# A change to a kernel

A Trainium2 kernel in Tile. Each change is traced through the code before it is run; then its result is given, and at the end why.

## The inputs

From the reference program:

~~~python
D_MODEL = 1024
BATCH = 1
SEQ = 256
DEPTH = 2
F32 = jnp.float32
GRID_W = 64
CTX_LEN = 256
EPS = 1e-6
LRU_WIDTH = D_MODEL // 2
LRU_BLOCKS = 8
LRU_BLOCK = LRU_WIDTH // LRU_BLOCKS
LRU_C = 8.0
CONV_W = 4
CONV_PAD = (2, 1)
GLA_HEADS = 4
GLA_DK = 64
GLA_DV = 128
GLA_KEY = GLA_HEADS * GLA_DK
GLA_VAL = GLA_HEADS * GLA_DV
GLA_RANK = 16
GLA_TAU = 16.0
GLA_CHUNK = 64
MIX_WIDTH = LRU_WIDTH + GLA_VAL
EVEN_SPLITS = (LRU_WIDTH, LRU_WIDTH, GLA_KEY, GLA_KEY, GLA_VAL, GLA_VAL, GLA_RANK, GLA_RANK)
EVEN_IN = sum(EVEN_SPLITS)
ATT_HEADS = 8
KV_HEADS = 2
Q_PER_KV = ATT_HEADS // KV_HEADS
HEAD_DIM = 128
ROPE_THETA = 10000.0
Q_BLOCK = 128
QKV_SPLITS = (ATT_HEADS * HEAD_DIM, KV_HEADS * HEAD_DIM, KV_HEADS * HEAD_DIM)
QKV_WIDTH = sum(QKV_SPLITS)
N_GROUPS = 4
EXPERTS_PER_GROUP = 4
N_EXPERTS = N_GROUPS * EXPERTS_PER_GROUP
EXPERT_HIDDEN = 512
TOP_K = 2
kernel_name = "hybrid_rglru_gla_gqa_hmoe_dit"
~~~

The reference program's inputs, by name, type and shape:

~~~text
x: float32 [1, 256, 1024]
c: float32 [1, 1024]
ctx: float32 [1, 256, 1024]
c_ctx: float32 [1024]
norm1: float32 [2, 1024]
norm2: float32 [2, 1024]
w_ada: float32 [2, 1024, 6144]
b_ada: float32 [2, 6144]
ev_w_in: float32 [1, 1024, 2592]
ev_conv_w: float32 [1, 4, 512]
ev_conv_b: float32 [1, 512]
ev_lru_wa: float32 [1, 2, 8, 64, 64]
ev_lru_ba: float32 [1, 2, 512]
ev_lru_wi: float32 [1, 2, 8, 64, 64]
ev_lru_bi: float32 [1, 2, 512]
ev_lru_lam: float32 [1, 2, 512]
ev_gla_wg: float32 [1, 2, 16, 256]
ev_gla_bg: float32 [1, 2, 256]
ev_gla_norm: float32 [1, 128]
ev_w_out: float32 [1, 1024, 1024]
od_w_qkv: float32 [1, 1024, 1536]
od_q_norm: float32 [1, 128]
od_k_norm: float32 [1, 128]
od_w_o: float32 [1, 1024, 1024]
moe_wg: float32 [2, 1024, 4]
moe_bg: float32 [2, 4]
moe_we: float32 [2, 1024, 16]
moe_be: float32 [2, 16]
moe_w1: float32 [2, 16, 1024, 512]
moe_w3: float32 [2, 16, 1024, 512]
moe_w2: float32 [2, 16, 512, 1024]
~~~

## The kernel

This version passes the check below. Parts that the changes do not touch are left out, as marked.

~~~python
from contextlib import ExitStack
import numpy as np
import concourse.bass as bass
import concourse.tile as tile
from concourse import mybir
from concourse._compat import with_exitstack
from concourse.masks import make_identity
F32 = mybir.dt.float32
F32R = mybir.dt.float32r
BF16 = mybir.dt.bfloat16
I32 = mybir.dt.int32
AF = mybir.ActivationFunctionType
ALU = mybir.AluOpType
AX = mybir.AxisListType
PSUM = bass.MemoryType.PSUM
DRAM = bass.MemoryType.DRAM
P = 128
D = 1024
KD = D // P
NTOK = 512
EPS = 1e-6
NE = 16
FAR = 16384.0
HEADS = 4
CH = 64
GELU_C = 0.7978845608028654
ADA_PER = 2
ADA_GAP = 8
N_TMP0 = 6
N_WIDE = 8
N_TMP1 = 21
N_ACC = 4
N_RAW = 4
N_SPLIT = 4
@with_exitstack
def backbone(ctx, tc, I, out, dbg=None):
    nc = tc.nc
    act, dve, pool, pe, sp = nc.scalar, nc.vector, nc.gpsimd, nc.tensor, nc.sync
    const = ctx.enter_context(tc.tile_pool(name="const", bufs=1))
    rt = ctx.enter_context(tc.tile_pool(name="rt", bufs=1))
    raw_p = ctx.enter_context(tc.tile_pool(name="raw", bufs=N_RAW))
    split_p = ctx.enter_context(tc.tile_pool(name="split", bufs=N_SPLIT))
    acc_p = ctx.enter_context(tc.tile_pool(name="acc", bufs=N_ACC, space=PSUM))
    aux_p = ctx.enter_context(tc.tile_pool(name="aux", bufs=3, space=PSUM))
    ada_p = ctx.enter_context(tc.tile_pool(name="ada", bufs=1, space=PSUM))
    dram = ctx.enter_context(tc.tile_pool(name="dram", bufs=1, space=DRAM))
    def D_(name, ap):
        if dbg is not None:
            dbg(name, ap)
    def acc():
        return acc_p.tile([P, 512], F32, tag="acc", name="acc")
    def aux():
        return aux_p.tile([P, 512], F32, tag="aux", name="aux")
    order, where = [], {}
    slots = [(raw_p, "raw")] * N_RAW
    def plan(key, src):
        where[key] = len(order)
        order.append((key, src))
    def plan_unit(name, w, b):
        for h in range(2):
            plan((name, b, h), w[b, :, h * 2048:(h + 1) * 2048])
    def ada_src(l, j, k):
        return I["w_ada"][l].rearrange("(p k) n -> p k n", k=KD)[:, k, j * 2048:(j + 1) * 2048]
    loaded = {}
    state = {"next": 0, "turn": 0}
    def feed(key):
        i = where[key]
        while state["next"] < min(len(order), i + len(slots)):
            k, src = order[state["next"]]
            pl, tag = slots[state["turn"] % len(slots)]
            r = pl.tile([P, 2048], F32, tag=tag, name="raw")
            sp.dma_start(r, src)
            loaded[k] = r
            state["next"] += 1
            state["turn"] += 1
        return loaded.pop(key)
    ada_left = [(l, j, k) for l in range(2) for j in range(3) for k in range(KD)]
    for _ in range(KD):
        plan(("ada", *ada_left[0]), ada_src(*ada_left.pop(0)))
    a_plan = []
    for n, b in enumerate((0, 1, 2, 3, 4)):
        for h in range(2):
            plan(("w_in", b, h), I["w_in"][b, :, h * 2048:(h + 1) * 2048])
# ... lines 84 to 88 left out
    def plan_ada(n):
        for a in ada_left[:n]:
            plan(("ada", *a), ada_src(*a))
        del ada_left[:n]
    plan_ada(ADA_GAP)
    def w13(n, l, e, h):
        w = I[("w1", "w3")[n]][l, e].rearrange("(p k) n -> p (k n)", k=KD)
        plan((n, l, e, h), w[:, h * 2048:(h + 1) * 2048])
    def w2_(l, e, h):
        w = I["w2"][l, e].rearrange("(p k) n -> p (k n)", k=4)
        plan((2, l, e, h), w[:, h * 2048:(h + 1) * 2048])
# ... lines 100 to 120 left out
    ident = const.tile([P, P], F32, name="ident")
    make_identity(nc, ident)
    cv = const.tile([P, KD, 2], F32, name="cv")
    sp.dma_start(cv, I["cvec"])
    n1c = const.tile([P, 2, KD], F32, name="n1c")
    sp.dma_start(n1c, I["n1c"])
    mod = [const.tile([P, 512], F32, name=f"mod{l}") for l in range(2)]
    for l in range(2):
        sp.dma_start(mod[l], I["bada"][l])
    cT = const.tile([P, KD, 42], F32, name="cT")
    pool.memset(cT, 0.0)
    ce = const.tile([P, KD, 2], F32, name="ce")
# ... lines 133 to 136 left out
    half_neg = const.tile([P, 16], F32, name="half_neg")
    pool.memset(half_neg, -0.5)
    def rsqrt(dst, ssum, n, scale):
        v = const.tile([P, n], F32, tag="rs_v", name="rs_v", bufs=3)
        dve.tensor_scalar(v, ssum, scale, EPS, op0=ALU.mult, op1=ALU.add)
        rsqrt_of(dst, v, n)
    def rsqrt_of(dst, v, n):
        t = const.tile([P, n], F32, tag="rs_t", name="rs_t", bufs=3)
        pool.tensor_tensor(dst, v, half_neg[:, 0:n], op=ALU.pow)
        dve.tensor_tensor(t, dst, dst, op=ALU.mult)
        dve.scalar_tensor_tensor(t, t, -0.5, v, op0=ALU.mult, op1=ALU.mult)
        dve.scalar_tensor_tensor(dst, t, 1.5, dst, op0=ALU.add, op1=ALU.mult)
    ada_ps = {}
    def ada_step(l, j, k):
        if k == 0:
            ada_ps["ps"] = ada_p.tile([P, 512], F32, tag="ada", name="ada")
        ps, b = ada_ps["ps"], 3 * l + j
        r = feed(("ada", l, j, k))
        for c in range(4):
            pe.matmul(ps[32 * c:32 * c + 32, :], cT[:, k, 10 - 2 * b:42 - 2 * b], r[:, c * 512:(c + 1) * 512],
                      start=(k == 0), stop=(k == KD - 1))
        if k == KD - 1:
            dve.tensor_tensor(mod[l], ps, mod[l], op=ALU.add)
    ada_todo = [(l, j, k) for l in range(2) for j in range(3) for k in range(KD)]
    def ada_go(n):
        for _ in range(min(n, len(ada_todo))):
            ada_step(*ada_todo.pop(0))
    def ada_cols(l):
        ps = aux()
        for q in range(4):
            pe.transpose(ps[:, q * P:(q + 1) * P], mod[l][:, q * P:(q + 1) * P], ident)
        v = ps.rearrange("p (q c r) -> p q c r", q=4, c=4)
        r0 = 6 * l
        A1 = const.tile([P, KD, 2], F32, name=f"A1{l}")
        B1 = const.tile([P, KD, 2], F32, name=f"B1{l}")
# ... lines 172 to 176 left out
        return A1, B1
    def rows(alloc, i, b, m, c, row_alloc=None):
        t = alloc("modc")
        pool.dma_start(t.rearrange("(c r) n -> c r n", r=32)[c:c + 2, 0, :],
                       m.rearrange("(c r) n -> c r n", r=32)[c:c + 2, 2 * b + i, :])
        out_ = []
        for h in range(2):
            r = (row_alloc or alloc)("row")
            pool.partition_broadcast(r, t[32 * (c + h):32 * (c + h) + 1, :])
            out_.append(r)
        return out_
    def carve(wide):
        left = []
        def take(name):
            if not left:
                w = wide(name)
                left.extend(w[:, m, :] for m in range(4))
            return left.pop(0)
        return take
    def scale2(alloc, l):
        n2 = alloc("n2")
        sp.dma_start(n2, I["n2rows"][l])
        dve.scalar_tensor_tensor(n2, mod[l], 1.0, n2, op0=ALU.add, op1=ALU.mult)
        return n2
    def split(src, on_act=True):
        hi = split_p.tile([P, 1024], F32R, tag="hi", name="whi")
        lo = split_p.tile([P, 1024], F32R, tag="lo", name="wlo")
        with tc.high_priority():
            if on_act:
                act.activation(hi, src, AF.Copy)
            else:
                dve.tensor_copy(hi, src)
            dve.tensor_tensor(lo, src, hi.bitcast(F32), op=ALU.subtract)
        return hi, lo
    def mm3(ps, a, b, first, last):
        pe.matmul(ps, a[0], b[0], start=first, stop=False)
        pe.matmul(ps, a[0], b[1], start=False, stop=False)
        pe.matmul(ps, a[1], b[0], start=False, stop=last)
    def unit_cols(name, b, hT, done, tokens_still, tiles=range(4), halves=(0, 1), after=None, on_act=True,
                  by_tile=False):
        hh, hl = hT
        pss = {m: acc() for m in tiles}
        for n, h in enumerate(halves):
            raw = feed((name, b, h))
            if by_tile and n == 1:
                parts = [split(raw[:, q * 1024:(q + 1) * 1024], on_act) for q in range(2)]
                for m in tiles:
                    for q, (wh, wl) in enumerate(parts):
                        for kk in range(2):
                            k = 4 * h + 2 * q + kk
                            tok = slice(m * P, (m + 1) * P)
                            w = [x[:, kk * 512:(kk + 1) * 512] for x in (wh, wl)]
                            mm3(pss[m], (hh[:, k, tok], hl[:, k, tok]), w, False, q + kk == 2)
                    done(m, pss[m])
                continue
            for q in range(2):
                wh, wl = split(raw[:, q * 1024:(q + 1) * 1024], on_act)
                for m in tiles:
                    for kk in range(2):
                        k = 4 * h + 2 * q + kk
                        first, last = n + q + kk == 0, n + q + kk == 3
                        tok = slice(m * P, (m + 1) * P)
                        if tokens_still:
                            w = [x[:, kk * 512:(kk + 1) * 512] for x in (wh, wl)]
                            mm3(pss[m], (hh[:, k, tok], hl[:, k, tok]), w, first, last)
                        else:
                            w = [x[:, kk * 512 + m * P:kk * 512 + (m + 1) * P] for x in (wh, wl)]
                            mm3(pss[m], w, (hh[:, k, :], hl[:, k, :]), first, last)
                    if n + q == 2:
                        done(m, pss[m])
            if after:
                after()
    xres = const.tile([P, 4, D], F32, name="xres")
    def norm_T(l, hp, wide):
        ss = const.tile([P, 4], F32, name=f"ss1{l}")
        rs = const.tile([P, 4], F32, name=f"rs1{l}")
        hhi = hp.tile([P, KD, NTOK], F32R, tag="hhi", name="hhi")
        hlo = hp.tile([P, KD, NTOK], F32R, tag="hlo", name="hlo")
        for t in range(4):
            jk = split_p.tile([P, D], F32R, tag="hi", name="jk")
            act.activation(jk, xres[:, t, :], AF.Square, accum_out=ss[:, t:t + 1])
            rsqrt(rs[:, t:t + 1], ss[:, t:t + 1], 1, 1.0 / D)
        xn = []
        for t in range(4):
            x = xres[:, t, :] if l == 0 else hp.tile([P, D], F32, tag="x4", name=f"xn{t}", bufs=4)
            dve.tensor_scalar(x, xres[:, t, :], rs[:, t:t + 1], None, op0=ALU.mult)
            xn.append(x)
        xts = []
# ... lines 265 to 273 left out
        if l == 0:
            ada_go(KD)
        A1, B1 = ada_cols(l)
        for k, xt in enumerate(xts):
            for i, sl in ((1, slice(0, 256)), (0, slice(256, 512))):
                dve.tensor_scalar(xt[:, sl], xt[:, sl], A1[:, k, i:i + 1], B1[:, k, i:i + 1],
                                  op0=ALU.mult, op1=ALU.add)
# ... lines 281 to 283 left out
    rwt = rt.tile([P, 2, KD, 20], F32, name="rwt")
    rbt = rt.tile([P, 2, 20], F32, name="rbt")
    pri = rt.tile([P, 4], F32, name="pri")
    tri = rt.tile([P, 2, P], BF16, name="tri")
    iota = rt.tile([P, P], F32, name="iota")
    tid = rt.tile([P, 4], F32, name="tid")
    def load_router():
        sp.dma_start(rwt, I["rw"])
        sp.dma_start(rbt, I["rb"])
        sp.dma_start(pri, I["pri"])
        sp.dma_start(iota, I["iota"])
        sp.dma_start(tid, I["tid"])
        pool.memset(tri, 1.0)
        pool.affine_select(tri[:, 0, :], tri[:, 0, :], pattern=[[1, P]], compare_op=ALU.is_gt, fill=0.0,
                           base=0, channel_multiplier=-1)
    h2d = {l: dram.tile([(4, 2)[l] * P, D], F32, name=f"h2d{l}") for l in range(2)}
    yd = {l: dram.tile([2 * (4, 2)[l] * P, D], F32, name=f"yd{l}") for l in range(2)}
    class Route:
        pass
    ssq = rt.tile([P, 4, 2], F32, name="ssq")
    def square(t, n):
        jk = split_p.tile([P, D], F32R, tag="hi", name="jk")
        act.activation(jk[:, 0:512], xres[:, t, n * 512:(n + 1) * 512], AF.Square, accum_out=ssq[:, t, n:n + 1])
        if n == 0:
            dve.tensor_scalar(ssq[:, t, 0:1], ssq[:, t, 0:1], 1.0 / D, EPS, op0=ALU.mult, op1=ALU.add)
        else:
            dve.scalar_tensor_tensor(ssq[:, t, 1:2], ssq[:, t, 1:2], 1.0 / D, ssq[:, t, 0:1],
                                     op0=ALU.mult, op1=ALU.add)
    def mod2(l, wide, tmp, streams):
        n2 = scale2(tmp, l)
        A2, B2 = {}, {}
        cut = carve(wide)
        for i in streams:
            A2[i] = rows(tmp, i, 3 * l + 2, n2, 0, cut)
        for i in streams:
            B2[i] = rows(tmp, i, 3 * l + 1, mod[l], 2, cut)
        return A2, B2
    def route(l, NT, tmp, stream, h2_of, AB):
        R = Route()
        t0 = 4 - NT
        A2, B2 = AB
        pl = ada_p.tile([P, 512], F32, tag="ada", name="pl") if l else acc()
        R.h2 = {}
        def tile_(t):
            i = stream(t)
            x = xres[:, t0 + t, :]
            rs = rt.tile([P, 1], F32, tag=f"r2{t}", name="r2")
            rsqrt_of(rs, ssq[:, t0 + t, 1:2], 1)
            h2 = R.h2[t] = h2_of(t)
            hv = h2.rearrange("q (k p) -> q p k", k=KD)
            for n in range(2):
                a = tmp("xa2")
                dve.scalar_tensor_tensor(a, x[:, n * 512:(n + 1) * 512], rs, A2[i][n], op0=ALU.mult, op1=ALU.mult)
                dve.tensor_tensor(hv[:, n * 64:(n + 1) * 64, :], a.rearrange("q (p k) -> q p k", k=KD),
                                  B2[i][n].rearrange("q (p k) -> q p k", k=KD), op=ALU.add)
            if l == 0:
                sp.dma_start(h2d[l][t * P:(t + 1) * P, :], h2)
            for hf in range(2):
                ps = aux()
                for kk in range(4):
                    k = 4 * hf + kk
                    pe.transpose(ps[:, kk * P:(kk + 1) * P], h2[:, k * P:(k + 1) * P], ident)
                hT = tmp("h2T")
                act.activation(hT, ps, AF.Copy)
                for kk in range(4):
                    pe.matmul(pl[:, t * 20:(t + 1) * 20], hT[:, kk * P:(kk + 1) * P], rwt[:, l, 4 * hf + kk, :],
                              start=(hf + kk == 0), stop=(4 * hf + kk == 7))
        R.tile = tile_
        R.finish = lambda: route_end(R, l, NT, pl)
        return R
    def route_end(R, l, NT, pl):
        NTK = NT * P
        def st(name, *shape):
            return rt.tile([P, NT, *shape], F32, tag=name, name=name)
        lg = st("lg", 20)
        dve.tensor_tensor(lg, pl[:, 0:NT * 20].rearrange("p (t e) -> p t e", t=NT),
                          rbt[:, l:l + 1, :].to_broadcast([P, NT, 20]), op=ALU.add)
        pri3 = pri.unsqueeze(1).to_broadcast([P, NT, 4])
        def bc(a, n=4):
            return a.to_broadcast([P, NT, n])
        def first_max(x, nm):
            m, eq, km, oh = st(nm + "m", 1), st(nm + "e", 4), st(nm + "k", 1), st(nm + "o", 4)
            dve.tensor_reduce(m, x, axis=AX.X, op=ALU.max)
            dve.tensor_tensor(eq, x, bc(m), op=ALU.is_equal)
            dve.tensor_tensor(eq, eq, pri3, op=ALU.mult)
            dve.tensor_reduce(km, eq, axis=AX.X, op=ALU.max)
            dve.tensor_tensor(oh, pri3, bc(km), op=ALU.is_equal)
            return m, oh
# ... lines 372 to 383 left out
        M = [st(f"M{k}", 4, 4) for k in range(2)]
# ... lines 385 to 388 left out
        M = [m.rearrange("p t g e -> p t (g e)") for m in M]
        Mb = rt.tile([P, NT, NE], BF16, tag="Mb", name="Mb")
# ... lines 391 to 407 left out
        cnt = rt.tile([P, 1], F32, tag="cnt", name="cnt")
        R.cnt = rt.tile([P, 1], I32, tag="cnti", name="cnti")
        dve.tensor_reduce(cnt, pp[:, 64:64 + NE], axis=AX.X, op=ALU.max)
        dve.tensor_copy(R.cnt, cnt)
        def prepare():
            tp_ = st("tp_", NE)
            R.pk = [st(f"pk{k}", 1) for k in range(2)]
            R.vals = []
            for k in range(2):
                dve.tensor_tensor(tp_, M[k], pos, op=ALU.mult)
                dve.tensor_reduce(R.pk[k], tp_, axis=AX.X, op=ALU.add)
                v = rt.tile([P, NT, 3, NE], F32, tag=f"vals{k}", name=f"vals{k}")
                row = rt.tile([P, NT], F32, tag=f"dst{k}", name=f"dst{k}")
                dve.tensor_scalar(row, tid[:, 0:NT], float(k * NTK), None, op0=ALU.add)
                for n, s in enumerate((tid[:, 0:NT], row, wq[k].rearrange("p t o -> p (t o)"))):
                    dve.tensor_tensor(v[:, :, n, :], M[k], s.unsqueeze(2).to_broadcast([P, NT, NE]), op=ALU.mult)
                R.vals.append(v)
        def tables(base, nm):
            ps = aux()
            for n in range(2 * NT):
                t, k = n // 2, n % 2
                oh = rt.tile([P, P], F32, tag="oh", name="oh", bufs=2)
                dve.tensor_scalar(oh, iota, float(base), R.pk[k][:, t, :], op0=ALU.add, op1=ALU.is_equal)
                pe.matmul(ps[:, 0:48], oh, R.vals[k][:, t].rearrange("p a e -> p (a e)"),
                          start=(n == 0), stop=(n == 2 * NT - 1))
            w = rt.tile([P, NE], F32, tag=nm + "w", name=nm + "w")
            ix = rt.tile([P, 2 * NE], I32, tag=nm + "i", name=nm + "i")
            far = rt.tile([P, 2 * NE], F32, tag=nm + "f", name=nm + "f")
            dve.tensor_scalar(far, ps[:, 0:32], 0.0, FAR, op0=ALU.is_equal, op1=ALU.mult)
            dve.scalar_tensor_tensor(far, ps[:, 0:32], -1.0, far, op0=ALU.add, op1=ALU.add)
            dve.tensor_copy(ix, far)
            dve.tensor_copy(w, ps[:, 32:48])
            return ix, w
        R.M, R.pos, R.wq, R.prepare, R.tables = M, pos, wq, prepare, tables
        return R
    def gather(l, dst, idx):
        n = h2d[l].shape[0]
        pool.indirect_dma_start(out=dst, out_offset=None, in_=h2d[l],
                                in_offset=bass.IndirectOffsetOnAxis(ap=idx, axis=0),
                                bounds_check=n - 1, oob_is_err=False)
    def scatter(l, idx, src):
        n = yd[l].shape[0]
        pool.indirect_dma_start(out=yd[l], out_offset=bass.IndirectOffsetOnAxis(ap=idx, axis=0),
                                in_=src, in_offset=None, bounds_check=n - 1, oob_is_err=False)
    def spare(l, wk, d4, e, jx, jw):
        ci = wk.tile([P, 2], I32, tag="ci", name="ci")
        cw = wk.tile([P, 1], F32, tag="cw", name="cw")
        dve.tensor_copy(ci[:, 0:1], jx[:, bass.ds(e, 1)])
        dve.tensor_copy(ci[:, 1:2], jx[:, bass.ds(e + NE, 1)])
        dve.tensor_copy(cw, jw[:, bass.ds(e, 1)])
        xg = d4("xgv")
        pool.memset(xg, 0.0)
        gather(l, xg, ci[:, 0:1])
        xT = d4("xTv")
        for hf in range(2):
            ps = aux()
            for kk in range(4):
                k = 4 * hf + kk
                pe.transpose(ps[:, kk * P:(kk + 1) * P], xg[:, k * P:(k + 1) * P], ident)
            act.activation(xT[:, hf * 512:(hf + 1) * 512], ps, AF.Copy)
        he = wk.tile([P, 4, P], F32, tag="he", name="hev")
        for m in range(4):
            ps = aux()
            for n, w in enumerate((I["w1"], I["w3"])):
                wt = d4("wv")
                src = w[l, bass.ds(e, 1)].rearrange("o (p k) n -> (o p) k n", k=KD)
                sp.dma_start(wt.rearrange("p (k n) -> p k n", k=KD), src[:, :, m * P:(m + 1) * P])
                for k in range(KD):
                    pe.matmul(ps[:, n * P:(n + 1) * P], xT[:, k * P:(k + 1) * P], wt[:, k * P:(k + 1) * P],
                              start=(k == 0), stop=(k == KD - 1))
            sl = wk.tile([P, 512], F32, tag="sl", name="slv")
            act.activation(sl[:, 0:P], ps[:, 0:P], AF.Silu)
            dve.tensor_tensor(he[:, m, :], sl[:, 0:P], ps[:, P:2 * P], op=ALU.mult)
        ps = aux()
        for k in range(4):
            pe.transpose(ps[:, k * P:(k + 1) * P], he[:, k, :], ident)
        hT = wk.tile([P, 512], F32, tag="sl", name="hTv")
        act.activation(hT, ps, AF.Copy)
        y = d4("yv")
        for m in range(4):
            wt = d4("wv")
            src = I["w2"][l, bass.ds(e, 1)].rearrange("o (k p) n -> (o p) k n", p=P)
            sp.dma_start(wt.rearrange("p (k n) -> p k n", k=4), src[:, :, m * 256:(m + 1) * 256])
            ps = aux()
            for k in range(4):
                pe.matmul(ps[:, 0:256], hT[:, k * P:(k + 1) * P], wt[:, k * 256:(k + 1) * 256],
                          start=(k == 0), stop=(k == 3))
            act.activation(y[:, m * 256:(m + 1) * 256], ps[:, 0:256], AF.Copy, scale=cw)
        scatter(l, ci[:, 1:2], y)
    for t in range(4):
        src = I["ctx"] if t < 2 else I["x"]
        sp.dma_start(xres[:, t, :], src[(t % 2) * P:(t % 2 + 1) * P, :])
    pa = ExitStack()
    hp = pa.enter_context(tc.tile_pool(name="hp", bufs=1))
    tp = pa.enter_context(tc.tile_pool(name="tp", bufs=N_TMP0))
    wp = pa.enter_context(tc.tile_pool(name="wp", bufs=N_WIDE))
    def tmp(name="t"):
        return tp.tile([P, 512], F32, tag="t", name=name)
    def wide(name="w"):
        return wp.tile([P, 2072], F32, tag="w", name=name)[:, 0:2048].rearrange("p (m n) -> p m n", m=4)
    hT = norm_T(0, hp, wide)
    pcol = const.tile([P, 4, 12], F32, name="pcol")
# ... lines 510 to 512 left out
    hb = const.tile([P, 4, 4], F32, name="hb")
    dve.tensor_scalar(hb, pcol[:, :, 5:9], 0.5, None, op0=ALU.mult)
    lam = pcol[:, :, 9:11]
    sp4, nsp4, e_, w_, w2s, s_ = (const.tile([P, 4, 2], F32, name=f"lam{n}") for n in range(6))
# ... lines 517 to 531 left out
    xa = wp.tile([P, 4, 518], F32, tag="w", name="xa")
# ... lines 533 to 535 left out
    def take_xa(m, ps):
        v = xa[:, m, :].rearrange("p (s n) -> p s n", s=2)
        act.activation(v[:, :, 2:258], ps.rearrange("p (s n) -> p s n", s=2), AF.Copy)
        u3 = u[:, m, :].rearrange("p (s n) -> p s n", s=2)
        dve.tensor_scalar(u3, v[:, :, 0:256], pcol[:, m, 0:1], pcol[:, m, 4:5], op0=ALU.mult, op1=ALU.add)
        for j in range(1, 4):
            dve.scalar_tensor_tensor(u3, v[:, :, j:j + 256], pcol[:, m, j:j + 1], u3,
                                     op0=ALU.mult, op1=ALU.add)
# ... lines 544 to 573 left out
    gbc = const.tile([P, 2, 2], F32, name="gbc")
    sp.dma_start(gbc, I["gbc"])
    gnb = const.tile([P, P], F32, name="gnb")
    sp.dma_start(gnb, I["gnb"])
    msk = const.tile([P, 2, P], I32, name="msk")
    sp.dma_start(msk, I["gmask"])
    wlr = hp.tile([P, KD, 32], F32, name="wlr")
# ... lines 581 to 585 left out
    def take_qk(m, ps):
        with tc.high_priority():
            act.activation(qk[:, m, :], ps, AF.Copy)
# ... lines 589 to 591 left out
    for kk in range(2):
# ... lines 593 to 620 left out
    dec = const.tile([P, 4, 8], F32, name="dec")
    for d in range(2):
        dd = slice(2 * d, 2 * d + 2)
        g4 = g[:, dd, :].rearrange("p n (c i) -> p (n c) i", i=CH)
        last = g4[:, :, CH - 1:CH] if d == 0 else g4[:, :, 0:1]
# ... lines 626 to 635 left out
    def take_v(m, ps):
        with tc.high_priority():
            act.activation(vt[:, m, :], ps, AF.Copy)
    unit_cols("w_in", 2, hT, take_v, True, after=lambda: ada_go(ADA_PER))
    kdT = wide("kdT")
    for n in range(4):
# ... lines 642 to 645 left out
    S = {}
    for d in range(2):
        seq = list(range(8)) if d == 0 else [3, 2, 1, 0, 7, 6, 5, 4]
        for ct in range(2):
            n4 = 2 * d + ct
            dsb = [aux(), aux()]
            for c in seq[:-1]:
                pr, t = c % 2, c // 2
                row = slice(pr * CH, (pr + 1) * CH)
                for hp_ in range(2):
                    h = 2 * ct + hp_
                    pe.matmul(dsb[pr][hp_ * CH:(hp_ + 1) * CH, t * P:(t + 1) * P],
                              kdT[row, n4, t * P + hp_ * CH:t * P + (hp_ + 1) * CH],
                              vt[row, t, h * P:(h + 1) * P], start=True, stop=True)
            st = xres[:, n4, :].rearrange("p (c e) -> p c e", c=8)
            for n, c in enumerate(seq[:-1]):
                nx = seq[n + 1]
                ds = dsb[c % 2][:, (c // 2) * P:(c // 2 + 1) * P]
# ... lines 664 to 670 left out
    def take_r(m, ps):
        th = sg[:, m, :]
        act.activation(th, ps, AF.Tanh, scale=0.5)
        dve.scalar_tensor_tensor(th, th, 1.0, ps, op0=ALU.add, op1=ALU.mult)
        th3 = th.rearrange("p (h e) -> p h e", h=4)
        dve.scalar_tensor_tensor(th3, th3, 0.5, gnb.unsqueeze(1).to_broadcast([P, 4, P]),
                                 op0=ALU.mult, op1=ALU.mult)
    unit_cols("w_in", 3, hT, take_r, True, after=lambda: ada_go(ADA_PER))
    oss = const.tile([P, 16], F32, name="oss")
    ors = const.tile([P, 16], F32, name="ors")
    ob = wide("ob")
    for tpr in range(2):
        for pr in range(2):
            row = slice(pr * CH, (pr + 1) * CH)
            at = {}
            for d in range(2):
# ... lines 687 to 689 left out
                for ti in range(2):
                    tok = slice((2 * tpr + ti) * P, (2 * tpr + ti + 1) * P)
                    for ct in range(2):
                        pe.matmul(ps[:, (2 * ti + ct) * P:(2 * ti + ct + 1) * P],
                                  kg[row, 2 * d + ct, tok], qg[row, 2 * d + ct, tok], start=True, stop=True)
                dve.copy_predicated(a.rearrange("p (n i) -> p n i", n=4),
                                    msk[:, d:d + 1, :].to_broadcast([P, 4, P]),
# ... lines 697 to 699 left out
            for ti in range(2):
                t = 2 * tpr + ti
                for ct in range(2):
                    h = 2 * ct + pr
                    reg = slice((2 * ti + ct) * P, (2 * ti + ct + 1) * P)
                    ops = [(ps[:, reg], at[d][:, reg], vt[:, t, h * P:(h + 1) * P], False) for d in range(2)]
                    for cp in range(2):
                        c = 2 * t + cp
                        dirs = [d for d in range(2) if c != (0, 3)[d]]
                        for d in dirs:
                            ops.append((ps[cp * CH:(cp + 1) * CH, reg], qg[row, 2 * d + ct, c * CH:(c + 1) * CH],
                                        S[d, ct][row, c, :], d == dirs[-1]))
                    for n, (o, l, r, last) in enumerate(ops):
                        pe.matmul(o, l, r, start=(n == 0), stop=last)
            o, jk = ob[:, 2 * tpr + pr, :], tmp("jk")
            act.activation(o, ps, AF.Copy)
            for ti in range(2):
                for ct in range(2):
                    reg = slice((2 * ti + ct) * P, (2 * ti + ct + 1) * P)
                    n = (2 * tpr + ti) * 4 + 2 * ct + pr
                    act.activation(jk[:, 0:P], o[:, reg], AF.Square, accum_out=oss[:, n:n + 1])
    rsqrt(ors, oss, 16, 1.0 / P)
    mhi = hp.tile([P, KD, NTOK], F32R, tag="hhi", name="mhi")
    mlo = hp.tile([P, KD, NTOK], F32R, tag="hlo", name="mlo")
    yb = sg
    for t in range(4):
        for h in range(4):
            n = 4 * t + h
            ct, pr = h // 2, h % 2
            reg = slice((2 * (t % 2) + ct) * P, (2 * (t % 2) + ct + 1) * P)
            hs_ = slice(h * P, (h + 1) * P)
            dve.scalar_tensor_tensor(yb[:, t, hs_], ob[:, 2 * (t // 2) + pr, reg], ors[:, n:n + 1],
                                     sg[:, t, hs_], op0=ALU.mult, op1=ALU.mult)
    ya = hsum[0]
    def take_ga(m, ps):
        x2, x3 = tmp("ga2"), tmp("ga3")
        act.activation(x2, ps, AF.Square)
        dve.tensor_scalar(x2, x2, 0.044715, 1.0, op0=ALU.mult, op1=ALU.add)
        dve.tensor_tensor(x3, x2, ps, op=ALU.mult)
        act.activation(x3, x3, AF.Tanh, scale=GELU_C)
        dve.scalar_tensor_tensor(x3, x3, 1.0, ps, op0=ALU.add, op1=ALU.mult)
        dve.scalar_tensor_tensor(ya[:, m, :], x3, 0.5, ya[:, m, :], op0=ALU.mult, op1=ALU.mult)
    unit_cols("w_in", 4, hT, take_ga, False, after=lambda: ada_go(ADA_PER))
    for b in range(4):
        ps = aux()
# ... lines 745 to 752 left out
    for t in range(4):
        src = I["ctx"] if t < 2 else I["x"]
        pool.dma_start(xres[:, t, :], src[(t % 2) * P:(t % 2 + 1) * P, :])
    cut = carve(wide)
    g1 = [rows(tmp, i, 1, mod[0], 0, cut) for i in range(2)]
    AB = mod2(0, wide, tmp, (0, 1))
    h2x = {}
    def h2_of(t):
        if t % 2 == 0:
            h2x[t // 2] = wide("h2x").rearrange("p m n -> p (m n)").rearrange("p (t d) -> p t d", t=2)
        return h2x[t // 2][:, t % 2, :]
    for n in range(2):
        if n == 1:
            R = route(0, 4, tmp, lambda t: int(t < 2), h2_of, AB)
        def add_res(t, ps, n=n):
            y = tmp("y")
            sl = slice(n * 512, (n + 1) * 512)
            dve.tensor_tensor(y, ps, g1[int(t < 2)][n], op=ALU.mult)
            dve.tensor_tensor(xres[:, t, sl], xres[:, t, sl], y, op=ALU.add)
            square(t, n)
            if n == 1:
                R.tile(t)
                ada_go(ADA_GAP // 4)
        unit_cols("w_out", n, (mhi, mlo), add_res, True, halves=(1, 0), by_tile=(n == 1))
    for t in range(4):
        D_(f"x1{t}", xres[:, t, :])
    R.finish()
    pa.close()
    pm = ExitStack()
    wk = pm.enter_context(tc.tile_pool(name="wk", bufs=2))
    def d4(name):
        return wk.tile([P, D], F32, tag="d4", name=name, bufs=5)
    R.prepare()
    ix, wgt = R.tables(0, "t0")
    rv = nc.values_load(R.cnt[0:1, 0:1], min_val=0, max_val=NTOK)
    with tc.If(rv > P):
        for base in range(P, NTOK, P):
            jx, jw = R.tables(base, "tv")
            with tc.For_i(0, NE, 1) as e:
                spare(0, wk, d4, e, jx, jw)
    xs, hs = {}, {}
    def prep_x(e):
        xg = d4("xg")
        if e < 5:
            pool.memset(xg, 0.0)
        gather(0, xg, ix[:, e:e + 1])
        xh = wk.tile([P, KD, P], F32R, tag="xh", name="xh")
        xl = wk.tile([P, KD, P], F32R, tag="xl", name="xl")
        for hf in range(2):
            ps = aux()
            for kk in range(4):
                k = 4 * hf + kk
                pe.transpose(ps[:, kk * P:(kk + 1) * P], xg[:, k * P:(k + 1) * P], ident)
            a, b = (x[:, 4 * hf:4 * hf + 4, :].rearrange("p k n -> p (k n)") for x in (xh, xl))
            act.activation(a, ps, AF.Copy)
            dve.tensor_tensor(b, ps, a.bitcast(F32), op=ALU.subtract)
        xs[e] = xh, xl
    def hidden(e, n, h):
        if h == 0:
            hs[e, n] = acc()
        raw = feed((n, 0, e, h))
        xh, xl = xs[e]
        for q in range(2):
            wh, wl = split(raw[:, q * 1024:(q + 1) * 1024])
            for kk in range(2):
                k = 4 * h + 2 * q + kk
                mm3(hs[e, n], (xh[:, k, :], xl[:, k, :]), [x[:, kk * 512:(kk + 1) * 512] for x in (wh, wl)],
                    k == 0, k == KD - 1)
    prep_x(0)
    prep_x(1)
    hidden(0, 0, 0)
    for e in range(NE):
        hidden(e, 0, 1)
        sl = wk.tile([P, 512], F32, tag="sl", name="sl")
        act.activation(sl, hs[e, 0], AF.Silu)
        hidden(e, 1, 0)
        hidden(e, 1, 1)
        he = wk.tile([P, 4, P], F32, tag="he", name="he")
        dve.tensor_tensor(he.rearrange("q k p -> q p k"), sl.rearrange("q (p k) -> q p k", k=4),
                          hs[e, 1].rearrange("q (p k) -> q p k", k=4), op=ALU.mult)
        ps = aux()
        for k in range(4):
            pe.transpose(ps[:, k * P:(k + 1) * P], he[:, k, :], ident)
        hh = wk.tile([P, 512], F32R, tag="hh", name="hh")
        hl = wk.tile([P, 512], F32R, tag="hl", name="hl")
        act.activation(hh, ps, AF.Copy)
        dve.tensor_tensor(hl, ps, hh.bitcast(F32), op=ALU.subtract)
        if e + 1 < NE:
            hidden(e + 1, 0, 0)
        py = [acc(), acc()]
        for h in range(2):
            raw = feed((2, 0, e, h))
            for q in range(2):
                wh, wl = split(raw[:, q * 1024:(q + 1) * 1024])
                k = 2 * h + q
                ks = slice(k * P, (k + 1) * P)
                for n in range(2):
                    ws = slice(n * 512, (n + 1) * 512)
                    mm3(py[n], (hh[:, ks], hl[:, ks]), (wh[:, ws], wl[:, ws]), k == 0, k == 3)
        if e + 2 < NE:
            prep_x(e + 2)
        y = d4("y")
        for n in range(2):
            act.activation(y[:, n * 512:(n + 1) * 512], py[n], AF.Copy, scale=wgt[:, e:e + 1])
        scatter(0, ix[:, NE + e:NE + e + 1], y)
    def rowt(name):
        return wk.tile([P, 512], F32, tag="g2", name=name, bufs=5)
    g2 = [rows(rowt, i, 2, mod[0], 2) for i in range(2)]
    def add_moe(l, d4, t, NT, g2):
        ya, yb = d4("ya"), d4("yb")
        for k, y in ((0, ya), (1, yb)):
            act.dma_start(y, yd[l][(k * NT + t) * P:(k * NT + t + 1) * P, :])
        dve.tensor_tensor(ya, ya, yb, op=ALU.add)
        for n in range(2):
            sl = slice(n * 512, (n + 1) * 512)
            x = xres[:, 4 - NT + t, sl]
            dve.tensor_tensor(ya[:, sl], ya[:, sl], g2[n], op=ALU.mult)
            dve.tensor_tensor(x, x, ya[:, sl], op=ALU.add)
    for t in range(4):
        add_moe(0, d4, t, 4, g2[int(t < 2)])
    pm.close()
    for t in range(4):
        D_(f"x2{t}", xres[:, t, :])
    pb = ExitStack()
    hp1 = pb.enter_context(tc.tile_pool(name="hp1", bufs=1))
    tp1 = pb.enter_context(tc.tile_pool(name="tp1", bufs=N_TMP1))
    def tmp1(name="t"):
        return tp1.tile([P, 512], F32, tag="t", name=name)
    def wide1(name):
        return hp1.tile([P, 4, 512], F32, tag="xw", name=name, bufs=2)
    rope = hp1.tile([P, 2, 2, 64], F32, name="rope")
    pool.dma_start(rope, I["rope"])
    qkn = hp1.tile([P, 2, P], F32, name="qkn")
    pool.dma_start(qkn, I["qkn"])
    hT = norm_T(1, hp1, wide1)
    def heads(raw, w, n, t):
        hs_ = hp1.tile([P, n], F32, tag="hs", name="hs", bufs=4)
        rs = hp1.tile([P, n], F32, tag="hr", name="hr", bufs=4)
        jk = hp1.tile([P, P], F32, tag="jk", name="jk", bufs=2)
        y = tmp1("hy")
        for h in range(n):
            act.activation(jk, raw[:, h * P:(h + 1) * P], AF.Square, accum_out=hs_[:, h:h + 1])
        rsqrt(rs, hs_, n, 1.0 / P)
        for h in range(n):
            sl = slice(h * P, (h + 1) * P)
            dve.scalar_tensor_tensor(y[:, sl].rearrange("p (two j) -> p j two", two=2),
                                     raw[:, sl].rearrange("p (j two) -> p j two", two=2), rs[:, h:h + 1],
                                     qkn[:, w, :].rearrange("p (j two) -> p j two", two=2),
                                     op0=ALU.mult, op1=ALU.mult)
# ... lines 902 to 916 left out
    def take_kv(t, ps):
        r = tmp1("kv")
        act.activation(r, ps, AF.Copy)
        vv[t] = r[:, 256:512]
        z = heads(r, 1, 2, t)
        pt = aux()
        for g in range(2):
            pe.transpose(pt[:, g * P:(g + 1) * P], z[:, g * P:(g + 1) * P], ident)
        for g in range(2):
            act.activation(kT[g][:, t * P:(t + 1) * P], pt[:, g * P:(g + 1) * P], AF.Copy)
    unit_cols("w_qkv", 2, hT, take_kv, True)
    qT = {}
    def take_q(b):
        def f(t, ps):
            r = tmp1("q")
            act.activation(r, ps, AF.Copy)
            z = heads(r, 0, 4, t)
            pt = aux()
            for h in range(4):
                pe.transpose(pt[:, h * P:(h + 1) * P], z[:, h * P:(h + 1) * P], ident)
            qT[b, t] = tmp1("qT")
            act.activation(qT[b, t], pt, AF.Copy)
        return f
    for b in range(2):
        unit_cols("w_qkv", b, hT, take_q(b), True, (2, 3))
    ohi = hp1.tile([P, KD, 256], F32R, tag="hhi", name="ohi")
    olo = hp1.tile([P, KD, 256], F32R, tag="hlo", name="olo")
    SC = float(P) ** -0.5
    for h in range(8):
        b, g = h // 4, h // 4
        pT = {}
        for t in (2, 3):
            ps = acc()
            pe.matmul(ps, qT[b, t][:, (h % 4) * P:(h % 4 + 1) * P], kT[g], start=True, stop=True)
            mx = hp1.tile([P, 1], F32, tag="mx", name="mx", bufs=4)
            sm = hp1.tile([P, 1], F32, tag="sm", name="sm", bufs=4)
            dve.tensor_reduce(mx, ps, axis=AX.X, op=ALU.max)
            dve.tensor_scalar(mx, mx, -SC, None, op0=ALU.mult)
            p = tmp1("p")
            act.activation(p, ps, AF.Exp, scale=SC, bias=mx, accum_out=sm)
            dve.reciprocal(sm, sm)
            dve.tensor_scalar(p, p, sm, None, op0=ALU.mult)
# ... lines 959 to 971 left out
        dve.tensor_tensor(olo[:, h, :], po[:, 0:256], ohi[:, h, :].bitcast(F32), op=ALU.subtract)
    ada_go(100)
    g1 = rows(tmp1, 0, 4, mod[1], 0)
    AB = mod2(1, wide1, tmp1, (0,))
    for n in range(2):
        if n == 1:
            R = route(1, 2, tmp1, lambda t: 0, lambda t: xres[:, t, :], AB)
        def add_res1(t, ps, n=n):
            y = tmp1("y")
            x = xres[:, 2 + t, n * 512:(n + 1) * 512]
            dve.tensor_tensor(y, ps, g1[n], op=ALU.mult)
            dve.tensor_tensor(x, x, y, op=ALU.add)
            square(2 + t, n)
            if n == 1:
                R.tile(t)
        unit_cols("w_o", n, (ohi, olo), add_res1, True, (0, 1), by_tile=(n == 1))
    R.finish()
    pb.close()
    pm = ExitStack()
    wk = pm.enter_context(tc.tile_pool(name="wk1", bufs=2))
    HC = P // 2
    def d4b(name):
        return wk.tile([P, D], F32, tag="d4", name=name, bufs=5)
    def rowt1(name):
        return wk.tile([P, 512], F32, tag="g2", name=name, bufs=3)
    g2 = rows(rowt1, 0, 5, mod[1], 2)
    rv = nc.values_load(R.cnt[0:1, 0:1], min_val=0, max_val=2 * P)
    with tc.If(rv > HC):
        z = d4b("z")
        pool.memset(z, 0.0)
        for t in range(4):
            pool.dma_start(yd[1][t * P:(t + 1) * P, :], z)
        for t in range(2):
            pool.dma_start(h2d[1][t * P:(t + 1) * P, :], R.h2[t])
        R.prepare()
        for base in range(HC, 2 * P, P):
            jx, jw = R.tables(base, "tv")
            with tc.For_i(0, NE, 1) as e:
                spare(1, wk, d4b, e, jx, jw)
        for t in range(2):
            add_moe(1, d4b, t, 2, g2)
    mt = rt.tile([P, 2, NE], F32, name="mt")
    pm_ = rt.tile([P, 2, NE], F32, name="pm_")
    wt = rt.tile([P, 2, NE], F32, name="wt")
    tw = rt.tile([P, 2, NE], F32, name="tw")
    dve.tensor_tensor(mt, R.M[0], R.M[1], op=ALU.add)
    dve.scalar_tensor_tensor(pm_, R.pos, 1.0, mt, op0=ALU.add, op1=ALU.mult)
    dve.tensor_scalar(pm_, pm_, -1.0, None, op0=ALU.add)
    OH, CT = [], {}
    for t in range(2):
        oh = wk.tile([P, NE, HC], F32, name=f"OH{t}", bufs=1)
# ... lines 1023 to 1027 left out
        dve.tensor_tensor(dst, R.M[k], R.wq[k].to_broadcast([P, 2, NE]), op=ALU.mult)
    dve.tensor_tensor(wt, wt, tw, op=ALU.add)
    xT = {}
    def gather_pair(p):
        x = wk.tile([P, KD, P], F32, tag="xT", name="xT")
        for hf in range(2):
            ps = ada_p.tile([P, 512], F32, tag="ada", name="gat")
            for kk in range(4):
                k = 4 * hf + kk
                for t in range(2):
                    pe.matmul(ps[:, kk * P:(kk + 1) * P], R.h2[t][:, k * P:(k + 1) * P],
                              OH[t][:, 2 * p:2 * p + 2, :].rearrange("p e s -> p (e s)"),
                              start=(t == 0), stop=(t == 1))
# ... lines 1041 to 1045 left out
    OW = []
    for t in range(2):
        ow = wk.tile([P, NE, HC], F32, name=f"OW{t}", bufs=1)
        pool.tensor_tensor(ow, OH[t], wt[:, t, :].unsqueeze(2).to_broadcast([P, NE, HC]), op=ALU.mult)
        OW.append(ow)
    def both(ps, p, lhsT, raws, sl, first, last):
        for o in range(2):
            pe.matmul(ps[o * HC:(o + 1) * HC, :], lhsT[:, o * HC:(o + 1) * HC], raws[o][:, sl], start=first, stop=last)
    for p in range(NE // 2):
# ... lines 1055 to 1057 left out
        for n in range(2):
            for h in range(2):
                raws = [feed((n, 1, 2 * p + o, h)) for o in range(2)]
                for kk in range(4):
                    k = 4 * h + kk
                    both(ps_[n], p, xT[p][:, k, :], raws, slice(kk * 512, (kk + 1) * 512), k == 0, k == KD - 1)
        sl = wk.tile([P, 512], F32, tag="sl", name="sl")
        act.activation(sl, ps_[0], AF.Silu)
        he = wk.tile([P, 4, P], F32, tag="he", name="he")
        dve.tensor_tensor(he.rearrange("q k p -> q p k"), sl.rearrange("q (p k) -> q p k", k=4),
                          ps_[1].rearrange("q (p k) -> q p k", k=4), op=ALU.mult)
        ps = ada_p.tile([P, 512], F32, tag="ada", name="heT")
        for k in range(4):
            pe.transpose(ps[:, k * P:(k + 1) * P], he[:, k, :], ident)
        hT_ = wk.tile([P, 512], F32, tag="hT", name="hT")
        act.activation(hT_, ps, AF.Copy)
        ps = ada_p.tile([P, 512], F32, tag="ada", name="cT")
        for t in range(2):
            pe.transpose(ps[:, t * P:(t + 1) * P], OW[t][:, 2 * p:2 * p + 2, :].rearrange("p e s -> p (e s)"), ident)
        ct_ = wk.tile([P, 256], F32, tag="ct", name="ct")
        act.activation(ct_, ps[:, 0:256], AF.Copy)
        py = [aux(), aux()]
        for h in range(2):
            raws = [feed((2, 1, 2 * p + o, h)) for o in range(2)]
            for kk in range(2):
                k = 2 * h + kk
                for n in range(2):
                    both(py[n], p, hT_[:, k * P:(k + 1) * P], raws,
                         slice(kk * D + n * 512, kk * D + (n + 1) * 512), k == 0, k == 3)
        y = wk.tile([P, D], F32, tag="y", name="y")
        for n in range(2):
# ... lines 1089 to 1093 left out
    for t in range(2):
        for n in range(2):
            sl = slice(n * 512, (n + 1) * 512)
            y = wk.tile([P, 512], F32, tag="sl", name="yo")
            x = xres[:, 2 + t, sl]
            dve.tensor_tensor(y, total[t][n], g2[n], op=ALU.mult)
            dve.tensor_tensor(x, x, y, op=ALU.add)
            sp.dma_start(out[0, t * P:(t + 1) * P, sl], x)
    pm.close()
_OUT_SHAPE = (1, 256, 1024)
# ... lines 1104 to 1121 left out
    def units(w, cols):
        w = w.reshape(KD, P, -1).transpose(1, 0, 2)
        return np.stack([w[:, :, c:c + 512].reshape(P, KD * 512) for c in cols])
# ... lines 1125 to 1137 left out
    rows = [*i["ev_conv_w"][0], i["ev_conv_b"][0], *i["ev_lru_ba"][0], *i["ev_lru_bi"][0], *i["ev_lru_lam"][0]]
# ... lines 1139 to 1155 left out
    same = j // CH == q // CH
# ... lines 1157 to 1169 left out
def kernel(**inputs):
    import concourse.bacc as bacc
    from concourse.bass_utils import run_bass_kernel_spmd
    feeds = _layout({k: np.asarray(v) for k, v in inputs.items()})
    nc = bacc.Bacc("TRN2", target_bir_lowering=False, num_devices=1)
    aps = {k: nc.dram_tensor(f"in_{k}_dram", v.shape, mybir.dt.from_np(v.dtype), kind="ExternalInput").ap()
           for k, v in feeds.items()}
    out = nc.dram_tensor("out_0_dram", _OUT_SHAPE, F32, kind="ExternalOutput").ap()
    with tile.TileContext(nc) as tc:
        backbone(tc, aps, out)
    r = run_bass_kernel_spmd(nc, [{f"in_{k}_dram": v for k, v in feeds.items()}], core_ids=[0])
    return r.results[0]["out_0_dram"]
~~~

## The check

Each version is built for the chip and then run in the instruction-level simulator with its race detector on. The run must end, and the outputs must be finite and agree with the reference within bounds. A version can fail by a data race, a semaphore race, a deadlock, NaN or inf, wrong values, a read of memory that it has not written, or a refusal by the build. The simulator fills memory that was never written with NaN and refuses most reads of bytes that still belong to an earlier tile. Tile gives a tile its slot at its first write; tiles of one tag take their slots in the order in which the code first writes them, while other ready work may be reordered; a deadlock over slots is found when the kernel is built. The race detector takes semaphore waits and drains, with what follows from them, as order. Queue order serves between TensorE's matmuls and transposes, except in the row-tile case below; on another engine it does not order a compute instruction's write after an earlier compute instruction's read, whatever the distance. It also counts as data races, when nothing orders them, two engines on one PSUM bank and 32-partition quadrant, reads included; two matmuls from different row tiles of one tiling mode into one bank and quadrant; and two Pool instructions in which different Q7 cores both read or both write the same 16 partitions, the cores being counted from each operand's start partition. A wait on an engine's compute instruction covers its earlier compute instructions. Most reads of SBUF or PSUM bytes last written under another tensor's name are refused, padding included.

## Change 1, to the kernel above

~~~diff
--- before.py
+++ after.py
@@ -26,6 +26,7 @@
 GELU_C = 0.7978845608028654
 ADA_PER = 2
 ADA_GAP = 8
+LAG = 1
 N_TMP0 = 6
 N_WIDE = 8
 N_TMP1 = 21
@@ -62,7 +63,7 @@
     def ada_src(l, j, k):
         return I["w_ada"][l].rearrange("(p k) n -> p k n", k=KD)[:, k, j * 2048:(j + 1) * 2048]
     loaded = {}
-    state = {"next": 0, "turn": 0}
+    state = {"next": 0, "turn": 0, "high": True}
     def feed(key):
         i = where[key]
         while state["next"] < min(len(order), i + len(slots)):
@@ -201,7 +202,9 @@
     def split(src, on_act=True):
         hi = split_p.tile([P, 1024], F32R, tag="hi", name="whi")
         lo = split_p.tile([P, 1024], F32R, tag="lo", name="wlo")
-        with tc.high_priority():
+        with ExitStack() as high:
+            if state["high"]:
+                high.enter_context(tc.high_priority())
             if on_act:
                 act.activation(hi, src, AF.Copy)
             else:
@@ -216,19 +219,21 @@
                   by_tile=False):
         hh, hl = hT
         pss = {m: acc() for m in tiles}
+        if by_tile:
+            parts = []
+            for h in halves:
+                raw = feed((name, b, h))
+                parts += [(4 * h + 2 * q, *split(raw[:, q * 1024:(q + 1) * 1024], on_act)) for q in range(2)]
+            for m in tiles:
+                tok = slice(m * P, (m + 1) * P)
+                for n, (k0, wh, wl) in enumerate(parts):
+                    for kk in range(2):
+                        w = [x[:, kk * 512:(kk + 1) * 512] for x in (wh, wl)]
+                        mm3(pss[m], (hh[:, k0 + kk, tok], hl[:, k0 + kk, tok]), w, n + kk == 0, n + kk == 4)
+                done(m, pss[m])
+            return
         for n, h in enumerate(halves):
             raw = feed((name, b, h))
-            if by_tile and n == 1:
-                parts = [split(raw[:, q * 1024:(q + 1) * 1024], on_act) for q in range(2)]
-                for m in tiles:
-                    for q, (wh, wl) in enumerate(parts):
-                        for kk in range(2):
-                            k = 4 * h + 2 * q + kk
-                            tok = slice(m * P, (m + 1) * P)
-                            w = [x[:, kk * 512:(kk + 1) * 512] for x in (wh, wl)]
-                            mm3(pss[m], (hh[:, k, tok], hl[:, k, tok]), w, False, q + kk == 2)
-                    done(m, pss[m])
-                continue
             for q in range(2):
                 wh, wl = split(raw[:, q * 1024:(q + 1) * 1024], on_act)
                 for m in tiles:
@@ -301,9 +306,8 @@
     class Route:
         pass
     ssq = rt.tile([P, 4, 2], F32, name="ssq")
-    def square(t, n):
-        jk = split_p.tile([P, D], F32R, tag="hi", name="jk")
-        act.activation(jk[:, 0:512], xres[:, t, n * 512:(n + 1) * 512], AF.Square, accum_out=ssq[:, t, n:n + 1])
+    def square(t, n, jk):
+        act.activation(jk, xres[:, t, n * 512:(n + 1) * 512], AF.Square, accum_out=ssq[:, t, n:n + 1])
         if n == 0:
             dve.tensor_scalar(ssq[:, t, 0:1], ssq[:, t, 0:1], 1.0 / D, EPS, op0=ALU.mult, op1=ALU.add)
         else:
@@ -338,6 +342,8 @@
                                   B2[i][n].rearrange("q (p k) -> q p k", k=KD), op=ALU.add)
             if l == 0:
                 sp.dma_start(h2d[l][t * P:(t + 1) * P, :], h2)
+        def logits(t):
+            h2 = R.h2[t]
             for hf in range(2):
                 ps = aux()
                 for kk in range(4):
@@ -348,7 +354,7 @@
                 for kk in range(4):
                     pe.matmul(pl[:, t * 20:(t + 1) * 20], hT[:, kk * P:(kk + 1) * P], rwt[:, l, 4 * hf + kk, :],
                               start=(hf + kk == 0), stop=(4 * hf + kk == 7))
-        R.tile = tile_
+        R.tile, R.logits = tile_, logits
         R.finish = lambda: route_end(R, l, NT, pl)
         return R
     def route_end(R, l, NT, pl):
@@ -769,11 +775,15 @@
             sl = slice(n * 512, (n + 1) * 512)
             dve.tensor_tensor(y, ps, g1[int(t < 2)][n], op=ALU.mult)
             dve.tensor_tensor(xres[:, t, sl], xres[:, t, sl], y, op=ALU.add)
-            square(t, n)
+            square(t, n, y)
             if n == 1:
                 R.tile(t)
-                ada_go(ADA_GAP // 4)
+                if t >= LAG:
+                    R.logits(t - LAG)
         unit_cols("w_out", n, (mhi, mlo), add_res, True, halves=(1, 0), by_tile=(n == 1))
+    for t in range(4 - LAG, 4):
+        ada_go(ADA_GAP // LAG)
+        R.logits(t)
     for t in range(4):
         D_(f"x1{t}", xres[:, t, :])
     R.finish()
@@ -784,12 +794,8 @@
         return wk.tile([P, D], F32, tag="d4", name=name, bufs=5)
     R.prepare()
     ix, wgt = R.tables(0, "t0")
-    rv = nc.values_load(R.cnt[0:1, 0:1], min_val=0, max_val=NTOK)
-    with tc.If(rv > P):
-        for base in range(P, NTOK, P):
-            jx, jw = R.tables(base, "tv")
-            with tc.For_i(0, NE, 1) as e:
-                spare(0, wk, d4, e, jx, jw)
+    def rowt(name):
+        return wk.tile([P, 512], F32, tag="g2", name=name, bufs=5)
     xs, hs = {}, {}
     def prep_x(e):
         xg = d4("xg")
@@ -818,11 +824,19 @@
                 k = 4 * h + 2 * q + kk
                 mm3(hs[e, n], (xh[:, k, :], xl[:, k, :]), [x[:, kk * 512:(kk + 1) * 512] for x in (wh, wl)],
                     k == 0, k == KD - 1)
+    state["high"] = False
     prep_x(0)
     prep_x(1)
+    rv = nc.values_load(R.cnt[0:1, 0:1], min_val=0, max_val=NTOK)
+    with tc.If(rv > P):
+        for base in range(P, NTOK, P):
+            jx, jw = R.tables(base, "tv")
+            with tc.For_i(0, NE, 1) as e:
+                spare(0, wk, d4, e, jx, jw)
     hidden(0, 0, 0)
     for e in range(NE):
         hidden(e, 0, 1)
+        state["high"] = True
         sl = wk.tile([P, 512], F32, tag="sl", name="sl")
         act.activation(sl, hs[e, 0], AF.Silu)
         hidden(e, 1, 0)
@@ -851,13 +865,12 @@
                     mm3(py[n], (hh[:, ks], hl[:, ks]), (wh[:, ws], wl[:, ws]), k == 0, k == 3)
         if e + 2 < NE:
             prep_x(e + 2)
+        if e == 4:
+            g2 = [rows(rowt, i, 2, mod[0], 2) for i in range(2)]
         y = d4("y")
         for n in range(2):
             act.activation(y[:, n * 512:(n + 1) * 512], py[n], AF.Copy, scale=wgt[:, e:e + 1])
         scatter(0, ix[:, NE + e:NE + e + 1], y)
-    def rowt(name):
-        return wk.tile([P, 512], F32, tag="g2", name=name, bufs=5)
-    g2 = [rows(rowt, i, 2, mod[0], 2) for i in range(2)]
     def add_moe(l, d4, t, NT, g2):
         ya, yb = d4("ya"), d4("yb")
         for k, y in ((0, ya), (1, yb)):
@@ -981,10 +994,12 @@
             x = xres[:, 2 + t, n * 512:(n + 1) * 512]
             dve.tensor_tensor(y, ps, g1[n], op=ALU.mult)
             dve.tensor_tensor(x, x, y, op=ALU.add)
-            square(2 + t, n)
+            square(2 + t, n, y)
             if n == 1:
                 R.tile(t)
         unit_cols("w_o", n, (ohi, olo), add_res1, True, (0, 1), by_tile=(n == 1))
+    for t in range(2):
+        R.logits(t)
     R.finish()
     pb.close()
     pm = ExitStack()
~~~

### Trace

**Step 1. Hunks in order.**
- `LAG = 1`; `state` gains `"high"`.
- `split` enters `tc.high_priority()` only if `state["high"]`.
- `unit_cols`, `by_tile` path: four splits first (tags `hi` and `lo`), then one complete accumulation per tile `m`.
- `square` writes its junk into a passed tile instead of a `hi` tile.
- `route`: transposes and router matmuls move into `logits` (`aux`, `pl`, tag `t`).
- Layer 0 `add_res` calls `R.logits(t - LAG)`; `ada_go` moves after the unit.
- The `If` with `spare` moves behind `prep_x(0)` and `prep_x(1)`; `high` is off until `hidden(0, 0, 1)` is issued.
- `g2` rows move into trip `e == 4`.
- Layer 1 calls `square(..., y)` and runs `logits` after `unit_cols`.

**Step 2. Accumulation in the new `by_tile` path.** For `w_out`, `halves=(1, 0)` gives `k0` = 4, 6, 0, 2. For `w_o` the positional `(0, 1)` is `tiles`, so halves stay (0, 1) and `k0` = 0, 2, 4, 6. `start` is `n + kk == 0`, met only at n=0, kk=0. `stop` is `n + kk == 4`, met only at n=3, kk=1, since n=2 reaches at most 3. Each `k0 + kk` pairs with columns `kk * 512` of the split made from `raw[:, q * 1024:...]`, which holds k = 4h+2q and the next. All eight k occur once. The sums are right.

**Step 3. Do four live splits fit, with no fifth allocation inside?** `N_SPLIT = 4`, so `hi` and `lo` have four slots each. All four parts are live until tile 3's matmuls. The old `square` would have asked for a fifth `hi` tile inside `done`, which would have waited on later matmuls. The new one uses `y`: `act.activation(jk, ...)` with `jk` as [P, 512]. No `hi` write remains between the fourth split and the end of the unit in either layer. The preceding unit's four pairs are freed by its own matmuls, which need nothing later. The slot question is answered by `square(t, n, y)`.

**Step 4. Is `y` still read after being overwritten?** The order is DVE writes `y`, DVE reads it into `xres`, then ACT squares `xres` into `y`. ACT's write depends on the DVE read and its input on the DVE write, both tracked by Tile. The output is fp32 in SBUF, 512 wide, with `accum_out` as before. Nothing reads `y` afterwards.

**Step 5. PSUM slots of tag `acc`, layer 0.** First writes after the n=0 unit's q0..q3 are p0, p1 and then `pl` (in `logits(0)`, called in `done(1)`), p2, p3. With four slots, p0, p1, `pl` and p2 take those of q0..q3, each read by `add_res` of n=0. p3 needs p0's slot, freed by `dve.tensor_tensor(y, ps, ...)` of tile 0, which precedes and does not need p3. Could `pl` block it? It holds one slot until `route_end`; p0's slot is independent. Afterwards `hs` and `py` find `pl` released by the `lg` add, as earlier. No cycle.

**Step 6. Router groups in one bank.** Trips: t=0 issues no logits; t=1 issues 0; t=2 issues 1; t=3 issues 2; the trailing `range(3, 4)` issues 3. All four columns sets are written once. Each group's `start` clears the bank's bits but not its data, as the Trainium skill's PSUM page says. Groups run one after another, so no partial sum is lost. p1, p2 and p3 lie in other banks. In layer 1, `pl` is the single `ada` slot, first written after `ada_go(100)` ended and its last bank was read into `mod[1]`. `gat` follows only after `R.finish()`.

**Step 7. `h2` and tag `t` lifetimes.** `h2x[0]` lives until `logits(1)` at t=2 and `h2x[1]` until `logits(3)`. Wide tiles then live are `g1`, A2, B2 and the two `h2x`, five of `N_WIDE = 8`. Tag `t` sees `y`, two `xa2`, two `h2T` a trip. Each is consumed by an instruction behind it in code order, and PE transposes of `h2[0]` wait for that data on DVE work of tile 0. `pa.close()` comes after the last `logits`. In layer 1 `h2` is `xres[:, t, :]` for t = 0, 1, not touched by `x` at rows 2 and 3.

**Step 8. Feed order.** Previously `w_out` block 1 halves, then 4 × 2 ada steps; now the same halves, then `ada_go(8)`. The consumption order is the same eight keys. Prefetch in `feed` of the second half loads `ada` raws into slots freed by splits. The `sp` stores of `h2` come after those loads and for their data wait only on DVE; the later loads come after the stores. In this stretch no raw load precedes something on which its slot's release depends.

**Step 9. The moved `If`.** `R.cnt` sits in `rt` and is not rewritten. `xh` and `xl` have `bufs=2`, both filled before the branch and read after; `spare` uses neither tag. Its tags are `d4`, `ci`, `cw`, `he`, `sl` and `aux`; the two `xg` are read by the transposes before the block. Raw tiles prefetched by the ada feeds already cross this branch, so values crossing it are nothing new. `hs[0, 0]` is first written after it.

**Step 10. `xg` without a memset from e = 5.** Rows with index `FAR` keep what the slot held. Could `xg5` land in a slot that only the skipped branch wrote? Non-branch first writes before it are now xg0, xg1, branch, xg2, y0, xg3, y1, xg4, y2. Under rotation the six after the branch cover all five slots. If slots are chosen otherwise, coverage depends on the allocator, whose selection rule is not printed; the lines show no slot that must stay unwritten. This remains a residual uncertainty.

**Step 11. Priority switch.** With `high` off, `hidden(0, 0, 0)` and `hidden(0, 0, 1)` split in ordinary order. Later high splits cannot overtake them for slots, as one tag's first writes keep code order. A hold-up there is delay, not a cycle.

**Step 12. `g2` at e = 4.** Six `g2` tiles, five slots: `modc`, two rows, `modc`, two rows; the sixth takes the first `modc`, freed by its broadcasts. `mod[0]` is final by then. Pool neighbours are `gather` for xg6 and `scatter` of y4, on other tiles; consecutive broadcasts write separate `row` tiles and read `t` at partitions 64 and 96. `add_moe` reads `g2` after the loop.

**Step 13. Left-out lines.** `route_end`, `norm_T`, `ada_cols` and the plan's tail are partly unseen; the diff does not alter them.

**Step 14. Weighing.** No fault follows from the printed lines. The riskiest new access is holding four `hi`/`lo` pairs through `done`, closed by `square(t, n, y)` no longer taking a `hi` tile. Next is the unmemset `xg5` slot after the moved branch. The forecast is a pass.

Verdict before the run: it passes the check (chance of passing: 80 in 100).

### Result

The version passed the check.

## Why change 1 passed

A near version deadlocked:

~~~text
DeadlockException: Deadlock detected!
Tile jk_1949 (needed by I-1950, InstActivation from kernel.py::311) is waiting for a slot of tag 'hi' of pool 'split' (bufs=4); all of that tag's slots are held by whi_1904, whi_1908, whi_1914, whi_1918.
Tile raw_3075 (needed by I-3076, InstDMACopy from kernel.py::73) is waiting for a slot of tag 'raw' (without tag= or offset=, a tile's tag is its name) of pool 'raw' (bufs=4); all of that tag's slots are held by raw_2193, raw_2199, raw_2205, raw_3053.
If the tiles on a line above must be live at the same time, raise bufs= for their tag or give some of them another tag.
  line 1194, in kernel: with tile.TileContext(nc) as tc:
~~~

From that version to this one:

~~~diff
--- before.py
+++ after.py
@@ -307,7 +307,6 @@
         pass
     ssq = rt.tile([P, 4, 2], F32, name="ssq")
-    def square(t, n):
-        jk = split_p.tile([P, D], F32R, tag="hi", name="jk")
-        act.activation(jk[:, 0:512], xres[:, t, n * 512:(n + 1) * 512], AF.Square, accum_out=ssq[:, t, n:n + 1])
+    def square(t, n, jk):
+        act.activation(jk, xres[:, t, n * 512:(n + 1) * 512], AF.Square, accum_out=ssq[:, t, n:n + 1])
         if n == 0:
             dve.tensor_scalar(ssq[:, t, 0:1], ssq[:, t, 0:1], 1.0 / D, EPS, op0=ALU.mult, op1=ALU.add)
@@ -777,5 +776,5 @@
             dve.tensor_tensor(y, ps, g1[int(t < 2)][n], op=ALU.mult)
             dve.tensor_tensor(xres[:, t, sl], xres[:, t, sl], y, op=ALU.add)
-            square(t, n)
+            square(t, n, y)
             if n == 1:
                 R.tile(t)
@@ -996,5 +995,5 @@
             dve.tensor_tensor(y, ps, g1[n], op=ALU.mult)
             dve.tensor_tensor(x, x, y, op=ALU.add)
-            square(2 + t, n)
+            square(2 + t, n, y)
             if n == 1:
                 R.tile(t)
~~~

The place most likely to break is the new `by_tile` path. It makes four splits before the first `done`, and `split_p` has `N_SPLIT = 4` slots per tag. All four `hi` tiles stay live until the last tile's matmuls, `mm3(pss[m], (hh[:, k0 + kk, tok], ...` with `m` the last of `tiles`. Those matmuls are written after the `done` of the earlier tiles.

The near version's `square` allocated a fifth tile there: `jk = split_p.tile([P, D], F32R, tag="hi", name="jk")`. Its message says that `jk_1949` waits for tag `hi`, with all slots held by `whi_1904, whi_1908, whi_1914, whi_1918`. Likely that is the first `jk` of the `w_out` n=1 unit. A cycle then follows from the code: the `jk` write feeds `ssq` and so `tile_(0)` and `logits(0)`, which first writes `pl`. `pl` shares tag `acc` with the tiles of `pss`, and its first write stands between those of tiles 1 and 2. The matmuls of tiles 2 and 3 therefore wait for it, while the four `whi` are freed only by the matmuls of tile 3. The `raw_3075` line is likely a consequence, as raw tiles wait for later splits.

The passing version has `square(t, n, y)`: the junk goes to `y`, already consumed by the `xres` add, so nothing between the splits and the last matmul asks for a `hi` slot. The old kernel kept only two pairs live through `done`, which left slots for `jk`. The rule is from the code and the message.

On a chip. No chip run of this version is shown, and a pass in the simulator leaves that open.

The trace in hindsight. The forecast was right. Step 3 decided it: four live `hi` tiles, and a fifth request only from the old `square`.

Step 12 holds in "Six `g2` tiles, five slots: `modc`, two rows, `modc`, two rows; the sixth takes the first `modc`": six tiles over five slots is right, and so is the reuse. Its "read `t` at partitions 64 and 96" also recounts, from `32 * (c + h)` with c=2.

Step 7's "five of `N_WIDE = 8`" recounts: `cut` for `g1` takes four rows, one wide tile; `mod2` carves eight rows, two tiles; two `h2x` make five. So it holds.

Step 10 left the slot choice for `xg5` as a guess; the pass settles it for these inputs in the simulator only. Step 13 rested on left-out lines.

To carry over. When a unit is changed to keep all `bufs` tiles of a tag live through a callback, check every allocation of that tag inside the callback, scratch outputs included: one that must be written before the last reader of the held tiles can close a slot cycle.
